# A change to a kernel

A Trainium2 kernel in raw Bass. Each change is traced through the code before it is run; then its result is given, and at the end why.

## The inputs

From the reference program:

~~~python
D_MODEL = 2048
BATCH = 1
SEQ = 256
DEPTH = 2
HEAD_DIM = 128
A_HEADS = 6
A_HALF = HEAD_DIM // 2
A_WIDTH = A_HEADS * HEAD_DIM
B_HEADS = 6
B_WIDTH = B_HEADS * HEAD_DIM
B_Q_RANK = 512
B_KV_RANK = 256
IDX_HEADS = 16
IDX_DIM = 64
TOPK_MAX = 256
C_GROUPS = 4
C_GROUP_DIM = 128
C_WIDTH = C_GROUPS * C_GROUP_DIM
CHUNK = 128
MIX_WIDTH = A_WIDTH + B_WIDTH + C_WIDTH
IN_SIZES = (A_WIDTH, A_WIDTH, A_WIDTH, B_Q_RANK, B_KV_RANK, IDX_DIM, IDX_HEADS, C_WIDTH, C_WIDTH)
IN_COLS = sum(IN_SIZES)
MEM_LEN = 256
X_HEADS = 4
X_DIM = 128
FFN_HIDDEN = ((-(-8 * D_MODEL // 3) + 255) // 256) * 256
REL_BUCKETS = 32
REL_MAX_DIST = 128
REL_HEADS = A_HEADS + B_HEADS
Q_BLOCK = 128
EPS = 1e-6
DEPTH_2 = 1
HEAD_DIM_2 = 64
N_Q_HEADS = D_MODEL // 128
N_KV_HEADS = 4
Q_PER_KV = N_Q_HEADS // N_KV_HEADS
ATTN_W = N_Q_HEADS * HEAD_DIM_2
KV_W = N_KV_HEADS * HEAD_DIM_2
WINDOW = 128
BLOCK = 128
SSM_W = D_MODEL // 2
GROUP = 16
N_GROUPS = SSM_W // GROUP
STATE = 64
NORM_EPS = 1e-6
def setup_inputs(seed=0):
    out = dict(first_inputs(seed))
    for name, value in second_inputs(seed + 1).items():
        if name != "x":
            out[name + "_2"] = value
    return out
def setup_inputs(seed=0):
    import zlib
    import numpy as np
    out = dict(_drawn_inputs(seed))
    spreads = {}
    factors = {'c_ln_g': 2.932,
     'c_ln_b': 6.368,
     'norm_w_2': 8.0,
     'q_norm_w_2': 8.0,
     'k_norm_w_2': 8.0,
     'sinks_2': 8.0,
     'A_re_2': 64.0,
     'A_im_2': 64.0,
     'log_dt_2': 64.0,
     'B_re_2': 64.0,
     'B_im_2': 64.0,
     'C_re_2': 64.0,
     'C_im_2': 64.0,
     'b_glu_2': 53.093}
    for name, (base, spread) in spreads.items():
        noise = np.random.default_rng([zlib.crc32(name.encode()), seed]).standard_normal(out[name].shape)
        drawn = base * np.exp(spread * noise) if base else spread * noise
        out[name] = __import__('jax').numpy.asarray(drawn.astype(out[name].dtype))
    for name, factor in factors.items():
        out[name] = (out[name] * factor).astype(out[name].dtype)
    return out
~~~

## The kernel

This version passes the check below. Parts that the changes do not touch are left out, as marked.

~~~python
import math
from contextlib import ExitStack
import concourse.bass as bass
import numpy as np
from concourse import mybir
F32 = mybir.dt.float32
F32R = mybir.dt.float32r
ALU = mybir.AluOpType
ACT = mybir.ActivationFunctionType
AX = mybir.AxisListType
P = 128
D = 2048
KD = D // P
T = 256
NT = T // P
L = 2
HA, HB, HX = 6, 6, 4
NIDX = 16
TOPK = 64
FF = 5632
# ... lines 21 to 25 left out
SLOTS = 4
# ... lines 27 to 31 left out
        self.units = kchunks // KU
        self.parity, self.turn = index % 2, index // 2
        self.end = unit + self.units
# ... lines 35 to 42 left out
NJ = FF // W
START = [(f"mem_{a}{l}", KD, W, form) for l in range(L) for a, form in (("k", "C"), ("v", "T"))]
MG, MU = plan(START)
LAYER = [("cq", KD, W, "T"), ("ckv", KD, 336, "T"), ("qk0", KD, W, "C"), ("qi0", 4, W, "C"), ("qi1", 4, W, "C"),
# ... lines 47 to 49 left out
MIXING = [name for name, *_ in LAYER]
# ... lines 51 to 57 left out
LG, LU = plan(LAYER)
# ... lines 59 to 82 left out
    units = [("unit", g, n) for g in groups for n in range(g.units)]
# ... lines 84 to 90 left out
def mixing_steps():
    ends, at = {}, 0
# ... lines 93 to 95 left out
    steps = [(ends[name] + (name not in ("ckv", "cu")), "out", name) for name in MIXING]
    steps += [(ends["cq"] + 2, "rs"), (ends["cq"] + 4, "rsb")]
    steps += [(ends["ckv"], "latents"), (ends["ckv"] + 3, "bq"), (ends["ckv"] + 3, "bkv")]
    at = ends["qi1"] + 2
# ... lines 100 to 102 left out
    for tag, at, pitch, late in (("b", ends["uv1"] + 2, 3, (1, 2, 3, 4)), ("a", ends["va1"] - 3, 2, (1, 2, 3, 4))):
# ... lines 104 to 112 left out
    if step in ("aL", "aT", "aV", "bL", "bT", "bV"):
        return [f"{step}{at[0]}"]
    if step in ("wL", "wT", "wV"):
# ... lines 116 to 132 left out
NCT = 8
def second_steps():
    steps = [(1, "head_rows"), (5, "head_turns")]
    for k in range(8):
        at = 6 + 2 * k
# ... lines 138 to 140 left out
    at, ends = 0, {}
    for name in names:
        at += SG[name].units
# ... lines 144 to 158 stand in the diff
SMIX = second_steps()
STURNS = [f"norm{q}" for q in range(4)] + [name for step in SMIX for name in turns_of(*step)]
STP = numbered(STURNS + ([] if len(STURNS) % 2 == 0 else ["end"]))
HIS = {n: i for i, n in enumerate(["bq", "bkv", "xV0", "xV1"] + [f"h{j}" for j in range(NJ)])}
COUNTS = {"unit": (LU, 48, MU), "acc": (LN // 2, 6, len(START) // 2), "turn": (NTP, 2, len(MTP)),
# ... lines 164 to 169 left out
class Pos:
    def __init__(self, layer, turn=None):
        self.layer, self.turn = layer, turn
    def n(self, kind, count):
        per, step, before = COUNTS[kind] if isinstance(kind, str) else (kind, 0, 0)
        if self.layer is None:
            return count
        value = self.layer * per + (before + count)
        return value if self.turn is None or not step else self.turn * step + value
# ... lines 179 to 193 left out
    _at += _n
NSC = _at
# ... lines 196 to 202 stand in the diff
        base = place[0]
        ctx.enter_context(nc.sbuf_tensor("arena", [P, (nc.sbuf_usable_end - base) // 4 - 16], F32))
        def at_offset(name, offset, shape, dt=F32):
            return nc.alloc_sbuf_tensor_at(name, shape, dt, offset=offset)
        def sb(name, shape, dt=F32):
            here = place[0]
# ... lines 209 to 227 left out
        bias = sb("bias", [P, HA + HB, T])
        ident = sb("ident", [P, P])
        mhalf = sb("mhalf", [P, 40])
        small = sb("small", [P, 384])
        spar = sb("spar", [P, NSC])
        ssm = sb("ssm", [P, 6, 32])
# ... lines 234 to 238 left out
        iota = sb("iota", [P, T])
# ... lines 240 to 244 left out
        r_at = place[0]
# ... lines 246 to 263 left out
        junk = at_offset("junk", r_at, [P, D])
        qxT = at_offset("qxT", r_at + 8192, [P, HX, T])
        sg = at_offset("sg", r_at, [P, NT, W])
# ... lines 267 to 272 stand in the diff
        oneh = at_offset("oneh", bias_at + 6144, [32, TOEP])
        relt = at_offset("relt", bias_at + 7680, [32, 12])
        memT = at_offset("memT", qp_at, [P, KD, T])
# ... lines 276 to 290 stand in the diff
        kT = at_offset("kT", r_at + 12288, [P, 4, T])
        vpad = at_offset("vpad", r_at + 16384, [P, NT, 4, 2, P])
# ... lines 293 to 300 stand in the diff
        zg = [at_offset(f"zg{n}", y_at + 4096 * n, [P, 4, T]) for n in range(2)]
# ... lines 302 to 307 left out
        sr = [at_offset(f"sr{n}", r_at + 4096 * n, [P, 4, T]) for n in range(2)]
        st = at_offset("st", r_at + 8192, [P, 4, T])
        bpad = [at_offset(f"bpad{n}", r_at + 12288 + 4096 * n, [P, 2, 4, P]) for n in range(2)]
# ... lines 311 to 316 left out
        def sem(name):
            return ctx.enter_context(nc.semaphore(name))
        raw_loaded = [sem(f"raw_loaded{s}") for s in range(SLOTS)]
# ... lines 320 to 394 left out
        ag_split = sem("ag_split")
# ... lines 396 to 403 stand in the diff
        ys_split = sem("ys_split")
# ... lines 405 to 426 left out
        one_, round_ = small[:, 248:249], small[:, 249:250]
        rsx = small[:, 250:252]
        lamp = small[:, 256:384].rearrange("p (a n) -> p a n", n=64)
        def flat(tensor):
            names = " ".join("abcd"[:len(tensor.shape) - 1])
            return tensor[tuple(slice(None) for _ in tensor.shape)].rearrange(f"p {names} -> p ({names})")
        def pcol(name, n=0):
            return par[:, PC[name].start + n:PC[name].start + n + 1]
        def take_turn(pe, pos, turn):
            pe.wait_ge(tp_read[turn % 2], pos.n("turn2", turn // 2 + 1))
            return tp[turn % 2]
        def see_turn(eng, pos, turn):
            eng.wait_ge(tp_full, pos.n("turn", turn + 1))
            return tp[turn % 2]
        def after_turn(eng, pos, turn):
            eng.wait_ge(tp_read[turn % 2], pos.n("turn2", turn // 2 + 2))
        def see_group(eng, pos, g):
            eng.wait_ge(unit_used, pos.n("unit", g.end + SLOTS))
            return (accC if g.form == "C" else acc)[g.parity]
        def after_group(eng, pos, g):
            eng.wait_ge(acc_read[g.parity], pos.n("acc", g.turn + 2))
# ... lines 448 to 452 left out
        ROUND = 1.5 * 2.0 ** 23
        PI_IN = 3.1415925
        HALF_IN = 0.49999997
# ... lines 456 to 492 left out
        def _(pe):
# ... lines 494 to 605 left out
            for layer in range(L):
# ... lines 607 to 742 left out
                def across(pos, j):
                    pe.wait_ge(gated, pos.n("gated", j + 1))
                    transposes(pos, LTP[f"h{j}"], [(c, t, hm[j % 2][:, t, c * P:(c + 1) * P])
                                                   for c in range(4) for t in range(NT)])
                def down(pos, j):
                    after_turn(pe, pos, LTP[f"h{j}"])
                    for n in range(4):
                        product(pos, LG[f"down{j}_{n}"], hTh, hTl)
                product(pos, LG["gate0"], xh, xl, unit_ready=ready)
                product(pos, LG["up0"], xh, xl)
                with pe.Fori(0, (NJ - 1) // 2) as turn:
                    here = Pos(layer, turn)
# ... lines 755 to 766 left out
            for step, *at in SMIX:
# ... lines 768 to 811 left out
                elif step == "inputs":
                    c = at[0]
                    pe.wait_ge(bc_loaded[c % 2], 16 * (c // 2 + 1))
                    if c == 0:
                        after_group(pe, pos, SG["u1"])
                    for m, part in enumerate(("re", "im")):
                        o = take_turn(pe, pos, STP[f"s{c}_{part}"])
                        for j in range(4):
                            last = nc.tensor.matmul(o[:, j, :], bpad[c % 2][:, m, j, :], uT[:, c, :],
                                                    start=True, stop=True)
                        last.then_inc(tp_full, 1)
# ... lines 823 to 828 stand in the diff
                            last = nc.tensor.matmul(o[:, 0, :], cpad[m][:, j * P:(j + 1) * P], sd[m][:, j, :],
# ... lines 830 to 842 left out
        class Splitter:
            LEAD = SLOTS - 1
            def __init__(self, split):
                self.split, self.next = split, 0
            def ahead(self, pos, g, limit=LU + SLOTS):
                while self.next < min(g.end + self.LEAD, limit):
                    self.split(pos, self.next)
                    self.next += 1
            def before(self, pos, g, n, limit):
                while self.next < min(g.unit + n + 1 + self.LEAD, limit):
                    self.split(pos, self.next)
                    self.next += 1
# ... lines 855 to 857 left out
        def _(act):
            def split(pos, u):
                s = u % SLOTS
                act.wait_ge(raw_loaded[s], pos.n("raw", 16 * (u // SLOTS + 1)))
                act.wait_ge(unit_used, pos.n("unit", u + 1))
                nc.scalar.activation(hi[s][:, :, :], raw[s][:, :, :], ACT.Copy).then_inc(hi_done, 1)
# ... lines 864 to 987 left out
            for layer in range(L):
# ... lines 989 to 994 left out
                for step, *at in MIX:
# ... lines 996 to 1041 left out
                    elif step == "ix":
# ... lines 1043 to 1048 left out
                        nc.scalar.activation(lg[n % 2][:, :, 0:P * (i + 1)], o[:, :, 0:P * (i + 1)], ACT.Relu,
                                             scale=float(64 ** -0.5)).then_inc(tp_read[LTP[f"ix{i}_{b}"] % 2], 1)
# ... lines 1051 to 1080 left out
                    elif step == "mix":
# ... lines 1082 to 1085 left out
                        else:
                            act.wait_ge(unit_used, pos.n("unit", LG["cu"].unit + 2 * n + 2 + SLOTS))
# ... lines 1088 to 1092 left out
                for i in range(NT):
                    act.wait_ge(max_ready, pos.n(14, 12 + i + 1))
                    o = see_turn(act, pos, LTP[f"xL{i}"])
                    for hd in range(HX):
                        last = nc.scalar.activation(xe[i][:, hd, :], o[:, hd, :], ACT.Exp, scale=rsx[:, i:i + 1],
                                                    bias=nmx[i][:, hd:hd + 1], accum_out=sm[i][:, hd:hd + 1])
                    last.then_inc(tp_read[LTP[f"xL{i}"] % 2], 1)
                for i in range(NT):
                    o = see_turn(act, pos, LTP[f"xT{i}"])
                    nc.scalar.activation(xz[i][:, :, :], o[:, :, :], ACT.Copy).then_inc(tp_read[LTP[f"xT{i}"] % 2], 1)
                    o = see_turn(act, pos, LTP[f"xV{i}"])
                    nc.scalar.activation(cqh[:, :, i * P:(i + 1) * P], o[:, :, 0:P], ACT.Copy).then_inc(x_hi, 1)
                squares_out(pos, 1, [LG[f"xo{n}"] for n in range(4)])
                raw_norm(pos, 2, "fpre", LTP, lambda c: pcol("f_pre_g", c), LG["gate0"])
                def gate(pos, j):
                    g = LG[f"gate{j}"]
                    units.ahead(pos, g)
                    a = see_group(act, pos, g)
                    if j:
                        act.wait_ge(gated, pos.n("gated", j))
                    else:
                        act.wait_ge(in_roots, pos.n("norm", 3 * NT))
                    for t in range(NT):
                        last = nc.scalar.activation(sg[:, t, :], a[:, t, :], ACT.Silu, scale=rs[:, t:t + 1])
                    last.then_inc(acc_read[g.parity], 1)
                def across(pos, j):
                    o = see_turn(act, pos, LTP[f"h{j}"])
# ... lines 1120 to 1133 stand in the diff
            pos = Pos(L)
            def ahead(name):
                units.ahead(pos, SG[name], SU)
            def read_out(name, out, func=ACT.Copy):
                g = SG[name]
                ahead(name)
                a = see_group(act, pos, g)
                nc.scalar.activation(out, a[:, :, :], func).then_inc(acc_read[g.parity], 1)
            norm(pos, 0, "norm", STP, lambda c: spar[:, SC["norm_w"].start + c:SC["norm_w"].start + c + 1], h,
                 SG["q0"])
            for n in range(2):
                read_out(f"q{n}", qt[:, :, n * W:(n + 1) * W])
            read_out("kv", kv[:, :, :])
            q_w, k_w = spar[:, SC["q_w"]], spar[:, SC["k_w"]]
            def w_exps(k):
                S = P * (k // 4 + 1)
                act.wait_ge(max_ready, pos.n(14, k + 1))
                for r in range(4):
# ... lines 1152 to 1157 stand in the diff
                elif step == "out":
                    name = at[0]
# ... lines 1160 to 1185 left out
                elif step == "head_turns":
                    for n in range(2):
                        o = see_turn(act, pos, STP[f"tq{n}"])
                        for m in range(2):
                            rows_ = slice(64 * m, 64 * m + 64)
                            last = nc.scalar.activation(QP[rows_, 4 * n:4 * n + 4, m, :], o[rows_, :, :], ACT.Copy,
                                                        scale=q_w[rows_, :])
                        last.then_inc(tp_read[STP[f"tq{n}"] % 2], 1)
                    o = see_turn(act, pos, STP["tk"])
                    nc.scalar.activation(kT[:, :, :], o[:, :, :], ACT.Copy, scale=k_w)\
                      .then_inc(tp_read[STP["tk"] % 2], 1)
                elif step == "wE":
                    w_exps(at[0])
                elif step == "wT":
# ... lines 1200 to 1202 left out
                    nc.scalar.activation(zg[k % 2][:, :, 0:S], o[:, :, 0:S], ACT.Copy)\
                      .then_inc(tp_read[STP[f"wT{k}"] % 2], 1)
                elif step == "wV":
                    k = at[0]
                    i, g = k // 4, k % 4
# ... lines 1208 to 1242 stand in the diff
                    act.wait_ge(skipped, NCT)
                    nc.scalar.activation(uT[:, half, :], uT[:, half, :], ACT.Gelu_apprx_tanh)
                    act.drain()
                    nc.scalar.activation(ysh[:, half, :], uT[:, half, :], ACT.Copy).then_inc(ys_hi, 1)
            b_glu = SC["b_glu"].start
            for n in range(2):
# ... lines 1249 to 1259 left out
                nc.scalar.activation(prh[:, 4 * n:4 * n + 4, :], sg2[:, :, :], ACT.Copy).then_inc(glu_hi, 1)
# ... lines 1261 to 1270 left out
        def _(dve):
            def split(pos, u):
                s = u % SLOTS
                dve.wait_ge(hi_done, pos.n("unit", u + 1))
                nc.vector.tensor_tensor(lo[s][:, :, :], raw[s][:, :, :], hi[s][:, :, :].bitcast(F32),
                                        ALU.subtract).then_inc(split_done, 1)
# ... lines 1277 to 1296 left out
            def branch_out(pos, k, groups, add=False):
                for n, g in enumerate(groups):
# ... lines 1299 to 1305 left out
                    part = y[:, :, n * W:(n + 1) * W]
# ... lines 1307 to 1448 left out
            for layer in range(L):
# ... lines 1450 to 1664 left out
                def across(pos, j):
                    dve.wait_ge(x_hi, pos.n("hi", HIS[f"h{j}"] + 1))
                    o = tp[LTP[f"h{j}"] % 2]
                    nc.vector.tensor_tensor(hTl[:, :, :], o[:, :, :], hTh[:, :, :].bitcast(F32), ALU.subtract)\
                      .then_inc(tp_read[LTP[f"h{j}"] % 2], 1)
                def gate(pos, j):
                    g = LG[f"up{j}"]
                    units.ahead(pos, g)
                    if j == 0:
                        nc.vector.memset(y[:, :, :], 0.0)
                        dve.wait_ge(in_roots, pos.n("norm", 3 * NT))
                    after_group(dve, pos, LG[f"gate{j}"])
                    a = see_group(dve, pos, g)
                    for t in range(NT):
                        last = nc.vector.scalar_tensor_tensor(hm[j % 2][:, t, :], a[:, t, :], rs[:, t:t + 1],
                                                              sg[:, t, :], ALU.mult, ALU.mult)
                    last.then_inc(acc_read[g.parity], 1)
                    dve.drain().then_inc(gated, 1)
                def down(pos, j):
                    for n in range(4):
                        g = LG[f"down{j}_{n}"]
                        units.ahead(pos, g)
                        a = see_group(dve, pos, g)
# ... lines 1688 to 1701 stand in the diff
            pos = Pos(L)
            def ahead(name):
                units.ahead(pos, SG[name], SU)
            dve.wait_ge(par2_loaded, 16)
            for q in range(4):
                add_quad(q, True)
            dve.drain()
# ... lines 1709 to 1715 stand in the diff
            sq = y[:, 0, :]
            nc.vector.tensor_tensor(sq, flat(qt), flat(qt), ALU.mult)
# ... lines 1718 to 1741 left out
            def w_max(k):
# ... lines 1743 to 1746 left out
                nc.vector.scalar_tensor_tensor(zg[k % 2][:, :, 0:S], o[:, :, 0:S], SCALE_A,
                                               window[:, T - S:T].unsqueeze(1).to_broadcast([P, 4, S]),
                                               ALU.mult, ALU.add).then_inc(tp_read[STP[f"wL{k}"] % 2], 1)
# ... lines 1750 to 1755 left out
                nc.vector.tensor_tensor(snk[k % 2], sinks_, mx[k % 2], ALU.subtract).then_inc(max_ready, 1)
            for step, *at in SMIX:
# ... lines 1758 to 1777 left out
                elif step == "out":
                    name = at[0]
                    n = int(name[-1])
                    if name in ("ag0", "ag1"):
# ... lines 1782 to 1785 left out
                        part = attnT[:, 4 * n:4 * n + 4, :]
                        nc.vector.tensor_tensor(part, part, sg2[:, :, :], ALU.mult).then_inc(ag_mul, 1)
# ... lines 1788 to 1791 left out
                    elif name in ("ap0", "ap1", "ap2", "ap3"):
                        g = SG[name]
                        after_group(dve, pos, SG[f"ga{n}"])
# ... lines 1795 to 1841 stand in the diff
                    for j, s in enumerate(range(4 * c, 4 * c + 4)):
                        for m in range(2):
                            nc.vector.tensor_tensor_scan(sr[m][:, j, :], ssm[:, 0, s:s + 1].to_broadcast([P, T]),
                                                         sd[m][:, j, :], 0.0, ALU.mult, ALU.add)
# ... lines 1846 to 1856 stand in the diff
                    nc.vector.tensor_tensor(sd[0][:, :, :], sd[0][:, :, :], st[:, :, :], ALU.subtract)
                    nc.vector.tensor_tensor(sd[1][:, :, :], sd[1][:, :, :], sr[1][:, :, :], ALU.add).then_inc(states, 1)
                elif step == "ys":
                    n = at[0]
                    half = slice(4 * n, 4 * n + 4)
# ... lines 1862 to 1864 left out
                elif step == "skip":
# ... lines 1866 to 1868 left out
                    nc.vector.scalar_tensor_tensor(uT[:, c, :], uT[:, c, :], spar[:, col:col + 1], o[:, 0, :],
                                                   ALU.mult, ALU.add).then_inc(tp_read[STP[f"s{c}_y"] % 2], 1)
                    dve.drain().then_inc(skipped, 1)
            for n in range(2):
# ... lines 1873 to 1889 left out
                nc.vector.tensor_tensor(prl[:, 4 * n:4 * n + 4, :], sg2[:, :, :], prh[:, 4 * n:4 * n + 4, :].bitcast(F32),
                                        ALU.subtract).then_inc(glu_split, 1)
            def merged_low(n):
                dve.wait_ge(mix_hi, pos.n(4, n + 1))
                nc.vector.tensor_tensor(xl[:, 4 * n:4 * n + 4, :], mixT[:, 4 * n:4 * n + 4, :],
                                        xh[:, 4 * n:4 * n + 4, :].bitcast(F32), ALU.subtract).then_inc(mix_split, 1)
            for n in range(4):
# ... lines 1897 to 1903 left out
                gate = gsv[:, 4 * n:4 * n + 4, :]
                nc.vector.tensor_tensor(gate, gate, a[:, :, :], ALU.mult).then_inc(acc_read[g.parity], 1)
                dve.drain()
                part = mixT[:, 4 * n:4 * n + 4, :]
                nc.vector.tensor_tensor(part, part, gate, ALU.add).then_inc(merged_done, 1)
            merged_low(3)
            for n in range(4):
# ... lines 1911 to 1913 left out
                part = h[:, :, n * W:(n + 1) * W]
                nc.vector.tensor_tensor(part, part, a[:, :, :], ALU.add).then_inc(acc_read[g.parity], 1)
        @block.gpsimd
        def _(pool):
# ... lines 1918 to 2010 left out
            pool.dma_start(sink[:, :], sinks.to_broadcast([P, NQ])).then_inc(sink_loaded, 16)
            nc.gpsimd.memset(window[:, :], 0.0)
            pool.drain()
            nc.gpsimd.affine_select(out=window[:, 0:P], in_=window[:, 0:P], compare_op=ALU.is_gt, fill=NEG, base=0,
                                    pattern=[[1, P]], channel_multiplier=-1)
            nc.gpsimd.affine_select(out=window[:, P:T], in_=window[:, P:T], compare_op=ALU.is_ge, fill=NEG, base=0,
                                    pattern=[[-1, P]], channel_multiplier=1).then_inc(window_ready, 1)
            nc.gpsimd.memset(flat(vpad), 0.0)
            nc.gpsimd.memset(flat(QP), 0.0)
            pool.wait_ge(q_squares, 1)
            roots(qrs, qss, 1.0 / 64, 40, q_roots)
def bucket_rows():
    n = np.maximum(T - 1 - np.arange(TOEP), 0)
# ... lines 2024 to 2069 left out
    return np.concatenate([cols[n] for n in PC], axis=1)
# ... lines 2071 to 2073 left out
    return np.concatenate([parts[n] for n in BR])
def second_blocks(a):
    w_in, at, blocks = a["w_in_2"], 0, {}
# ... lines 2077 to 2087 left out
def second_params(a):
    state = lambda v: np.asarray(v).reshape(32, P).T
    cols = {"norm_w": columns(a["norm_w_2"]), "mem_g": columns(a["mem_g"]), "q_w": np.tile(a["q_norm_w_2"], 2)[:, None],
            "k_w": np.tile(a["k_norm_w_2"], 2)[:, None], "b_glu": columns(a["b_glu_2"]),
            "skip": columns(a["D_skip_2"]), "A_re": state(a["A_re_2"]), "A_im": state(a["A_im_2"]),
            "log_dt": state(np.repeat(a["log_dt_2"], 64))}
    return np.concatenate([cols[n] for n in SC], axis=1)
def input_maps(a):
    out = np.zeros((NCT, P, 2, 4, P), np.float32)
    for m, b in enumerate((a["B_re_2"], a["B_im_2"])):
        for g in range(64):
            c, q = g // 8, g % 8
# ... lines 2100 to 2111 stand in the diff
    a = {n: np.asarray(v) for n, v in inputs.items()}
    stream = [units_of(a["x_wkv"][l][:, n].reshape(D, W), MG[f"mem_{'kv'[n]}{l}"]) for l in range(L) for n in range(2)]
    for l in range(L):
# ... lines 2115 to 2129 left out
        "b_pad": input_maps(a),
        "c_pack": output_maps(a),
    }
    arrays = {f"in_{n}": np.ascontiguousarray(v) for n, v in arrays.items()}
    nc = bacc.Bacc("TRN2", target_bir_lowering=False, num_devices=1)
    ins = [nc.dram_tensor(n, v.shape, F32, kind="ExternalInput").ap() for n, v in arrays.items()]
# ... lines 2136 to 2141 stand in the diff
~~~

## The check

Each version is built for the chip and then run in the instruction-level simulator with its race detector on. The run must end, and the outputs must be finite and agree with the reference within bounds. A version can fail by a data race, a semaphore race, a deadlock, NaN or inf, wrong values, a read of memory that it has not written, or a refusal by the build. The simulator fills memory that was never written with NaN and refuses most reads of bytes that still belong to an earlier tile.

## Change 1, to the kernel above

~~~diff
--- before.py
+++ after.py
@@ -144,15 +144,15 @@
         ends[name] = at
     steps = [(ends[name] + (3 if name == "ag0" else 1), "out", name) for name in names[:-1]] + \
         sorted(steps, key=lambda step: (step[0], step[-1] if len(step) == 3 else -1))
-    steps += [(23, "whole", 0), (23, "angles", 0), (24, "turns", 0), (25, "whole", 1)]
+    steps += [(0, "turns", 0), (24, "turns", 1)]
     pitch = 11.3
     for c in range(NCT):
-        scan = [(0, "inputs", c), (1, "back", c), (2, "maps", c), (2.8, "scan", c), (4, "forward", c), (5, "join", c),
+        scan = [(0, "inputs", c), (1, "back", c), (2.8, "scan", c), (4, "forward", c), (5, "join", c),
                 (7.2, "outputs", c), (7.9, "skip", c)]
         if c + 1 < NCT:
-            scan += [(5.2, "angles", c + 1), (7, "turns", c + 1)]
+            scan += [(8.1, "maps", c + 1)]
         if c + 2 < NCT:
-            scan += [(8.5, "whole", c + 2)]
+            scan += [(7, "turns", c + 2)]
         steps += [(25 + pitch * c + at * pitch / 8.2, *step) for at, *step in scan]
     steps += [(ends["gs2"] - 3, "ys", 0), (ends["gs2"] - 2.5, "ys", 1)]
     return woven([SG[name] for name in names], steps) + [("out", names[-1])]
@@ -196,7 +196,7 @@
 TOEP = 384
 NQ = 16
 def build(nc, stream, x, mem, params, rows, post_g, sparams, sinks, onehot, rel, b_pad, c_pack, out,
-          toep_scratch, mem_scratch):
+          toep_scratch, mem_scratch, turn_scratch, map_scratch):
     ctx = ExitStack()
     with ctx:
         place = [nc.sbuf_base + (-nc.sbuf_base) % 512]
@@ -267,6 +267,14 @@
         hm = [at_offset(f"hm{n}", r_at + 4096 * (1 + n), [P, NT, W]) for n in range(2)]
         rsb = sb("rsb", [P, T])
         rs_wide = sb("rs_wide", [P, NT, P])
+        made_at = r_at + 12288
+        turn_a = at_offset("turn_a", made_at, [P, 4, T])
+        turn_b = at_offset("turn_b", made_at + 4096, [P, 4, T])
+        made = [at_offset(f"made{n}", made_at + 8192 + 8192 * n, [P, 2, 4, T]) for n in range(2)]
+        craw = at_offset("craw", made_at + 8192, [P, 2, 4 * NCT, 32])
+        maps = at_offset("maps", made_at + 16384, [P, 2, 4 * NCT, 32])
+        ctmp = [at_offset(f"ctmp{n}", made_at + 4096 * n, [P, 4 * NCT, 32]) for n in range(2)]
+        assert made_at + 24576 <= place[0] + 4096
         hTh = at_offset("hTh", qp_at, [P, 4, T], F32R)
         hTl = at_offset("hTl", qp_at + 4096, [P, 4, T], F32R)
         toep = at_offset("toep", bias_at, [12, TOEP])
@@ -276,15 +284,15 @@
         memkv = at_offset("memkv", r_at + 8192, [P, L, 2, 4 * T])
         m_at = row_at
         uT = at_offset("uT", m_at, [P, NCT, T])
-        rotc = at_offset("rotc", m_at + 8192, [P, 4, T])
-        rots = at_offset("rots", m_at + 12288, [P, 4, T])
+        rotc = [at_offset("rotc0", m_at + 8192, [P, 4, T]), None]
+        rots = [at_offset("rots0", m_at + 12288, [P, 4, T]), None]
         sd = [at_offset(f"sd{n}", m_at + 16384 + 4096 * n, [P, 4, T]) for n in range(2)]
         window = at_offset("window", m_at + 24576, [P, T])
         sink = at_offset("sink", m_at + 25600, [P, NQ])
         QP = at_offset("QP", qp_at, [P, 8, 2, T])
         r_at = qp_at + 16384
-        turn_a = at_offset("turn_a", r_at + 20480, [P, 4, T])
-        turn_b = at_offset("turn_b", r_at + 41984, [P, 4, T])
+        rotc[1] = at_offset("rotc1", r_at + 20480, [P, 4, T])
+        rots[1] = at_offset("rots1", r_at + 41984, [P, 4, T])
         assert r_at + 41984 + 4096 <= nc.sbuf_usable_end - 64
         qt = at_offset("qt", r_at, [P, NT, NQ * 64])
         kv = at_offset("kv", r_at + 8192, [P, NT, W])
@@ -293,8 +301,6 @@
         attnT = at_offset("attnT", r_at + 24576, [P, 8, T])
         sg2 = at_offset("sg2", r_at + 32768, [P, 4, T])
         cpad = [at_offset(f"cpad{n}", r_at + 36864 + 2560 * n, [P, 5 * P]) for n in range(2)]
-        craw = at_offset("craw", m_at + 26240, [P, 2, 4, 32])
-        craw2 = at_offset("craw2", m_at + 25728, [P, 4, 32])
         sw = at_offset("sw", gpost_at, [P, 14, 32])
         angle_hi = at_offset("angle_hi", gpost_at + 2048, [P, 32], F32R)
         kdup = at_offset("kdup", y_at + 8192, [P, NT, 4, 2, 64])
@@ -396,8 +402,14 @@
         bc_loaded = [sem(f"bc_loaded{n}") for n in range(2)]
         whole = sem("whole")
         angles = sem("angles")
+        craw_loaded = sem("craw_loaded")
+        maps_made = sem("maps_made")
+        maps_stored = sem("maps_stored")
         maps_loaded = sem("maps_loaded")
+        maps_cleared = sem("maps_cleared")
         turned = sem("turned")
+        turns_stored = [sem(f"turns_stored{n}") for n in range(2)]
+        turns_loaded = [sem(f"turns_loaded{n}") for n in range(2)]
         states = sem("states")
         skipped = sem("skipped")
         ys_hi = sem("ys_hi")
@@ -823,6 +835,7 @@
                 elif step == "outputs":
                     c = at[0]
                     pe.wait_ge(states, c + 1)
+                    pe.wait_ge(maps_loaded, 32 * (c + 1))
                     o = take_turn(pe, pos, STP[f"s{c}_y"])
                     for j in range(4):
                         for m in range(2):
@@ -1120,14 +1133,60 @@
                     nc.scalar.activation(hTh[:, :, :], o[:, :, :], ACT.Copy).then_inc(x_hi, 1)
                 gate(pos, 0)
                 units.ahead(pos, LG["up0"])
-                with act.Fori(0, (NJ - 1) // 2) as turn:
-                    here = Pos(layer, turn)
-                    for j in (1, 2):
-                        gate(here, j)
-                        across(here, j - 1)
-                        units.ahead(here, LG[f"up{j}"])
-                        units.ahead(here, LG[f"down{j - 1}_3"])
-                units.next = LG[f"down{NJ - 2}_3"].end + units.LEAD
+                if layer < L - 1:
+                    with act.Fori(0, (NJ - 1) // 2) as turn:
+                        here = Pos(layer, turn)
+                        for j in (1, 2):
+                            gate(here, j)
+                            across(here, j - 1)
+                            units.ahead(here, LG[f"up{j}"])
+                            units.ahead(here, LG[f"down{j - 1}_3"])
+                    units.next = LG[f"down{NJ - 2}_3"].end + units.LEAD
+                else:
+                    act.dma_start(craw[:, :, :, :].rearrange("p m s w -> p (m s w)"), c_pack).then_inc(craw_loaded, 16)
+                    for j in range(1, NJ):
+                        c = j - 2
+                        makes = 0 <= c < NCT
+                        if makes:
+                            if c == 0:
+                                act.wait_ge(maps_made, 1)
+                            for half in range(2):
+                                units.before(pos, LG[f"gate{j}"], 2 * half, LU + SLOTS)
+                                act.drain()
+                                for b in range(2 * half, 2 * half + 2):
+                                    n = 4 * c + b
+                                    nc.scalar.activation(turn_a[:, b, :], iota[:, :], ACT.Copy, scale=ssm[:, 3, n:n + 1])
+                                    last = nc.scalar.activation(turn_b[:, b, :], iota[:, :], ACT.Identity,
+                                                                scale=ssm[:, 5, n:n + 1], bias=round_)
+                            last.then_inc(whole, 1)
+                        gate(pos, j)
+                        across(pos, j - 1)
+                        if makes:
+                            cos_, sin_ = made[c % 2][:, 0, :, :], made[c % 2][:, 1, :, :]
+                            units.before(pos, LG[f"up{j}"], 3, LU + SLOTS)
+                            act.wait_ge(angles, c + 1)
+                            if c == 1:
+                                act.wait_ge(maps_stored, 16)
+                            elif c > 1:
+                                act.wait_ge(turns_stored[c % 2], 16 * (c // 2))
+                            nc.scalar.activation(sin_, turn_a[:, :, :], ACT.Sin, scale=2 * math.pi)
+                            nc.scalar.activation(cos_, turn_a[:, :, :], ACT.Sin, scale=math.pi)
+                            units.before(pos, LG[f"up{j}"], 5, LU + SLOTS)
+                            act.drain()
+                            nc.scalar.activation(cos_, cos_, ACT.Square, scale=math.sqrt(2.0))
+                            act.drain()
+                            nc.scalar.activation(cos_, cos_, ACT.Identity, scale=-1.0, bias=one_).then_inc(turned, 1)
+                            units.before(pos, LG[f"up{j}"], 6, LU + SLOTS)
+                            act.wait_ge(turned, c + 1)
+                            act.dma_start(turn_scratch[c:c + 1, :, :, :].rearrange("c p m w -> (c p) (m w)"),
+                                          made[c % 2][:, :, :, :].rearrange("p m j t -> p (m j t)"))\
+                               .then_inc(turns_stored[c % 2], 16)
+                        units.ahead(pos, LG[f"up{j}"])
+                        units.ahead(pos, LG[f"down{j - 1}_3"])
+                        if j == 1:
+                            act.wait_ge(maps_made, 1)
+                            act.dma_start(map_scratch.rearrange("p m s w -> p (m s w)"),
+                                          maps[:, :, :, :].rearrange("p m s w -> p (m s w)")).then_inc(maps_stored, 16)
                 across(pos, NJ - 1)
                 squares_out(pos, 2, [LG[f"down{NJ - 1}_{n}"] for n in range(4)], added=True)
                 units.new_layer()
@@ -1152,6 +1211,10 @@
                     nc.scalar.activation(ze[k % 2][:, r, 0:S], zg[k % 2][:, r, 0:S], ACT.Exp,
                                          bias=nmx[k % 2][:, r:r + 1], accum_out=sm[k % 2][:, r:r + 1])
                 nc.scalar.activation(esk[k % 2], snk[k % 2], ACT.Exp).then_inc(exp_ready, 1)
+            def load_maps(c):
+                for m in range(2):
+                    act.dma_start(cpad[m][:, :].rearrange("p (j w) -> p j w", w=160)[:, :, 0:32],
+                                  map_scratch[:, m, 4 * c:4 * c + 4, :]).then_inc(maps_loaded, 16)
             for step, *at in SMIX:
                 if step == "unit":
                     units.before(pos, *at, SU)
@@ -1208,35 +1271,29 @@
                     o = see_turn(act, pos, STP[f"wV{k}"])
                     nc.scalar.activation(attnT[:, 2 * g:2 * g + 2, i * P:(i + 1) * P], o[:, 0:2, 0:P], ACT.Copy)\
                       .then_inc(tp_read[STP[f"wV{k}"] % 2], 1)
-                elif step == "whole":
-                    c = at[0]
-                    act.drain()
-                    for j in range(4):
-                        n = 4 * c + j
-                        nc.scalar.activation(turn_a[:, j, :], iota[:, :], ACT.Copy, scale=ssm[:, 3, n:n + 1])
-                        last = nc.scalar.activation(turn_b[:, j, :], iota[:, :], ACT.Identity,
-                                                    scale=ssm[:, 5, n:n + 1], bias=round_)
-                    last.then_inc(whole, 1)
-                    if c == 0:
-                        act.dma_start(flat(bpad[0]), b_pad[0:P, :]).then_inc(bc_loaded[0], 16)
                 elif step == "turns":
                     c = at[0]
-                    if c:
-                        act.wait_ge(states, c)
-                    act.dma_start(flat(craw), c_pack[c * P:(c + 1) * P, :]).then_inc(maps_loaded, 16)
-                    act.wait_ge(angles, c + 1)
-                    nc.scalar.activation(rots[:, :, :], turn_a[:, :, :], ACT.Sin, scale=2 * math.pi)
-                    nc.scalar.activation(rotc[:, :, :], turn_a[:, :, :], ACT.Sin, scale=math.pi)
-                    act.drain()
-                    nc.scalar.activation(rotc[:, :, :], rotc[:, :, :], ACT.Square, scale=math.sqrt(2.0))
-                    act.drain()
-                    nc.scalar.activation(rotc[:, :, :], rotc[:, :, :], ACT.Identity, scale=-1.0, bias=one_)\
-                      .then_inc(turned, 1)
-                    if c + 1 < NCT:
-                        if c:
-                            after_turn(act, pos, STP[f"s{c - 1}_im"])
-                        act.dma_start(flat(bpad[(c + 1) % 2]), b_pad[(c + 1) * P:(c + 2) * P, :])\
-                           .then_inc(bc_loaded[(c + 1) % 2], 16)
+                    if c >= 2:
+                        act.wait_ge(states, c - 1)
+                    act.wait_ge(turns_stored[c % 2], 16 * (c // 2 + 1))
+                    act.dma_start(flat(rotc[c % 2]), turn_scratch[c:c + 1, :, 0, :].rearrange("c p w -> (c p) w"))\
+                       .then_inc(turns_loaded[c % 2], 16)
+                    act.dma_start(flat(rots[c % 2]), turn_scratch[c:c + 1, :, 1, :].rearrange("c p w -> (c p) w"))\
+                       .then_inc(turns_loaded[c % 2], 16)
+                    if c == 0:
+                        act.wait_ge(maps_stored, 16)
+                        act.wait_ge(maps_cleared, 1)
+                        load_maps(0)
+                    elif c == 1:
+                        for b in range(2):
+                            act.dma_start(flat(bpad[b]), b_pad[b * P:(b + 1) * P, :]).then_inc(bc_loaded[b], 16)
+                    else:
+                        after_turn(act, pos, STP[f"s{c - 2}_im"])
+                        act.dma_start(flat(bpad[c % 2]), b_pad[c * P:(c + 1) * P, :]).then_inc(bc_loaded[c % 2], 16)
+                elif step == "maps":
+                    c = at[0]
+                    see_turn(act, pos, STP[f"s{c - 1}_y"])
+                    load_maps(c)
                 elif step == "ys":
                     n = at[0]
                     half = slice(4 * n, 4 * n + 4)
@@ -1688,14 +1745,57 @@
                         nc.vector.tensor_tensor(y[:, :, n * W:(n + 1) * W], y[:, :, n * W:(n + 1) * W], a[:, :, :],
                                                 ALU.add).then_inc(acc_read[g.parity], 1)
                 gate(pos, 0)
-                with dve.Fori(0, (NJ - 1) // 2) as turn:
-                    here = Pos(layer, turn)
-                    for j in (1, 2):
-                        units.ahead(here, LG[f"gate{j}"])
-                        across(here, j - 1)
-                        gate(here, j)
-                        down(here, j - 1)
-                units.next = LG[f"down{NJ - 2}_3"].end + units.LEAD
+                if layer < L - 1:
+                    with dve.Fori(0, (NJ - 1) // 2) as turn:
+                        here = Pos(layer, turn)
+                        for j in (1, 2):
+                            units.ahead(here, LG[f"gate{j}"])
+                            across(here, j - 1)
+                            gate(here, j)
+                            down(here, j - 1)
+                    units.next = LG[f"down{NJ - 2}_3"].end + units.LEAD
+                else:
+                    def make_maps(part):
+                        gain = [ssm[:, 1 + m, :].unsqueeze(2).to_broadcast([P, 4 * NCT, 32]) for m in range(2)]
+                        first, other = ctmp[0][:, :, :], ctmp[1][:, :, :]
+                        if part == 0:
+                            dve.wait_ge(craw_loaded, 16)
+                        dve.drain()
+                        if part < 4:
+                            m = part % 2
+                            nc.vector.tensor_tensor(ctmp[m][:, :, :], craw[:, m, :, :], gain[m if part < 2 else 1 - m],
+                                                    ALU.mult)
+                        if part == 1:
+                            dve.drain()
+                            nc.vector.tensor_tensor(maps[:, 0, :, :], first, other, ALU.subtract)
+                        if part == 4:
+                            nc.vector.scalar_tensor_tensor(maps[:, 1, :, :], first, -1.0, other, ALU.mult, ALU.subtract)\
+                              .then_inc(maps_made, 1)
+                    for j in range(1, NJ):
+                        c = j - 2
+                        g = LG[f"gate{j}"]
+                        if j == 1:
+                            for part in range(5):
+                                units.before(pos, g, part, LU + SLOTS)
+                                make_maps(part)
+                        elif c < NCT:
+                            units.before(pos, g, 3, LU + SLOTS)
+                            dve.wait_ge(whole, c + 1)
+                            nc.vector.scalar_tensor_tensor(turn_a[:, :, :], turn_b[:, :, :], ROUND, turn_a[:, :, :],
+                                                           ALU.subtract, ALU.subtract)
+                            units.before(pos, g, 4, LU + SLOTS)
+                            dve.drain()
+                            for b, s in enumerate(range(4 * c, 4 * c + 4)):
+                                nc.vector.scalar_tensor_tensor(turn_a[:, b, :], iota[:, :], ssm[:, 4, s:s + 1],
+                                                               turn_a[:, b, :], ALU.mult, ALU.subtract)
+                            units.before(pos, g, 5, LU + SLOTS)
+                            dve.drain()
+                            nc.vector.tensor_scalar(turn_a[:, :, :], turn_a[:, :, :], HALF_IN, -HALF_IN, ALU.min, ALU.max)\
+                              .then_inc(angles, 1)
+                        units.ahead(pos, g)
+                        across(pos, j - 1)
+                        gate(pos, j)
+                        down(pos, j - 1)
                 across(pos, NJ - 1)
                 branch_out(pos, 2, [LG[f"down{NJ - 1}_{n}"] for n in range(4)], add=True)
                 units.new_layer()
@@ -1709,7 +1809,8 @@
             norm(pos, 0, "norm", STP, lambda c: spar[:, SC["norm_w"].start + c:SC["norm_w"].start + c + 1], h,
                  SG["q0"])
             for m in range(2):
-                nc.vector.memset(cpad[m][:, :], 0.0)
+                last = nc.vector.memset(cpad[m][:, :], 0.0)
+            last.then_inc(maps_cleared, 1)
             ahead("q1")
             for name in ("q0", "q1"):
                 after_group(dve, pos, SG[name])
@@ -1795,47 +1896,20 @@
                         a = see_group(dve, pos, g)
                         nc.vector.tensor_tensor(mixT[:, 4 * n:4 * n + 4, :], sg2[:, :, :], a[:, :, :], ALU.mult)\
                           .then_inc(acc_read[g.parity], 1)
-                elif step == "maps":
-                    c = at[0]
-                    dve.wait_ge(maps_loaded, 16 * (c + 1))
-                    gain = [ssm[:, 1 + m, 4 * c:4 * c + 4].unsqueeze(2).to_broadcast([P, 4, 32]) for m in range(2)]
-                    diag = [cpad[m][:, :].rearrange("p (j w) -> p j w", w=160)[:, :, 0:32] for m in range(2)]
-                    tmp = [small[:, 256:384].rearrange("p (j w) -> p j w", w=32), craw2[:, :, :]]
-                    nc.vector.tensor_tensor(tmp[0], craw[:, 0, :, :], gain[0], ALU.mult)
-                    nc.vector.tensor_tensor(tmp[1], craw[:, 1, :, :], gain[1], ALU.mult)
-                    dve.drain()
-                    nc.vector.tensor_tensor(diag[0], tmp[0], tmp[1], ALU.subtract)
-                    dve.drain()
-                    nc.vector.tensor_tensor(tmp[0], craw[:, 0, :, :], gain[1], ALU.mult)
-                    nc.vector.tensor_tensor(tmp[1], craw[:, 1, :, :], gain[0], ALU.mult)
-                    dve.drain()
-                    nc.vector.scalar_tensor_tensor(diag[1], tmp[0], -1.0, tmp[1], ALU.mult, ALU.subtract)
                 elif step == "back":
                     c = at[0]
-                    dve.wait_ge(turned, c + 1)
+                    dve.wait_ge(turns_loaded[c % 2], 32 * (c // 2 + 1))
                     o = see_turn(dve, pos, STP[f"s{c}_re"])
-                    nc.vector.tensor_tensor(sd[0][:, :, :], o[:, :, :], rotc[:, :, :], ALU.mult)
-                    nc.vector.tensor_tensor(sr[0][:, :, :], o[:, :, :], rots[:, :, :], ALU.mult)\
+                    nc.vector.tensor_tensor(sd[0][:, :, :], o[:, :, :], rotc[c % 2][:, :, :], ALU.mult)
+                    nc.vector.tensor_tensor(sr[0][:, :, :], o[:, :, :], rots[c % 2][:, :, :], ALU.mult)\
                       .then_inc(tp_read[STP[f"s{c}_re"] % 2], 1)
                     o = see_turn(dve, pos, STP[f"s{c}_im"])
-                    nc.vector.tensor_tensor(sd[1][:, :, :], o[:, :, :], rotc[:, :, :], ALU.mult)
-                    nc.vector.tensor_tensor(st[:, :, :], o[:, :, :], rots[:, :, :], ALU.mult)\
+                    nc.vector.tensor_tensor(sd[1][:, :, :], o[:, :, :], rotc[c % 2][:, :, :], ALU.mult)
+                    nc.vector.tensor_tensor(st[:, :, :], o[:, :, :], rots[c % 2][:, :, :], ALU.mult)\
                       .then_inc(tp_read[STP[f"s{c}_im"] % 2], 1)
                     dve.drain()
                     nc.vector.tensor_tensor(sd[0][:, :, :], sd[0][:, :, :], st[:, :, :], ALU.add)
                     nc.vector.tensor_tensor(sd[1][:, :, :], sd[1][:, :, :], sr[0][:, :, :], ALU.subtract)
-                elif step == "angles":
-                    c = at[0]
-                    dve.wait_ge(whole, c + 1)
-                    nc.vector.scalar_tensor_tensor(turn_a[:, :, :], turn_b[:, :, :], ROUND, turn_a[:, :, :],
-                                                   ALU.subtract, ALU.subtract)
-                    dve.drain()
-                    for j, s in enumerate(range(4 * c, 4 * c + 4)):
-                        nc.vector.scalar_tensor_tensor(turn_a[:, j, :], iota[:, :], ssm[:, 4, s:s + 1],
-                                                       turn_a[:, j, :], ALU.mult, ALU.subtract)
-                    dve.drain()
-                    nc.vector.tensor_scalar(turn_a[:, :, :], turn_a[:, :, :], HALF_IN, -HALF_IN, ALU.min, ALU.max)\
-                      .then_inc(angles, 1)
                 elif step == "scan":
                     c = at[0]
                     dve.drain()
@@ -1846,11 +1920,11 @@
                     dve.drain()
                 elif step == "forward":
                     c = at[0]
-                    nc.vector.tensor_tensor(sd[0][:, :, :], sr[0][:, :, :], rotc[:, :, :], ALU.mult)
-                    nc.vector.tensor_tensor(sd[1][:, :, :], sr[0][:, :, :], rots[:, :, :], ALU.mult)
-                    nc.vector.tensor_tensor(st[:, :, :], sr[1][:, :, :], rots[:, :, :], ALU.mult)
+                    nc.vector.tensor_tensor(sd[0][:, :, :], sr[0][:, :, :], rotc[c % 2][:, :, :], ALU.mult)
+                    nc.vector.tensor_tensor(sd[1][:, :, :], sr[0][:, :, :], rots[c % 2][:, :, :], ALU.mult)
+                    nc.vector.tensor_tensor(st[:, :, :], sr[1][:, :, :], rots[c % 2][:, :, :], ALU.mult)
                     dve.drain()
-                    nc.vector.tensor_tensor(sr[1][:, :, :], sr[1][:, :, :], rotc[:, :, :], ALU.mult)
+                    nc.vector.tensor_tensor(sr[1][:, :, :], sr[1][:, :, :], rotc[c % 2][:, :, :], ALU.mult)
                 elif step == "join":
                     c = at[0]
                     dve.drain()
@@ -2100,12 +2174,12 @@
             out[c, 16 * q:16 * q + 16, m, q // 2, 64 * (q % 2):64 * (q % 2) + 64] = b[g].T
     return out.reshape(NCT * P, -1)
 def output_maps(a):
-    out = np.zeros((NCT, P, 2, 4, 32), np.float32)
+    out = np.zeros((P, 2, NCT, 4, 32), np.float32)
     for m, w in enumerate((a["C_re_2"], a["C_im_2"])):
         for g in range(64):
             c, q = g // 8, g % 8
-            out[c, 64 * (q % 2):64 * (q % 2) + 64, m, q // 2, 16 * (q % 2):16 * (q % 2) + 16] = w[g].T
-    return out.reshape(NCT * P, -1)
+            out[64 * (q % 2):64 * (q % 2) + 64, m, c, q // 2, 16 * (q % 2):16 * (q % 2) + 16] = w[g].T
+    return out.reshape(P, -1)
 def kernel(**inputs):
     from concourse import bacc
     from concourse.bass_utils import run_bass_kernel_spmd
@@ -2136,6 +2210,8 @@
     out = nc.dram_tensor("out", (T, D), F32, kind="ExternalOutput").ap()
     toep_scratch = nc.dram_tensor("toep_scratch", (P * 12 * TOEP,), F32, kind="Internal").ap()
     mem_scratch = nc.dram_tensor("mem_scratch", (L, P, 2 * 4 * T), F32, kind="Internal").ap()
-    build(nc, *ins, out, toep_scratch, mem_scratch)
+    turn_scratch = nc.dram_tensor("turn_scratch", (NCT, P, 2, 4 * T), F32, kind="Internal").ap()
+    map_scratch = nc.dram_tensor("map_scratch", (P, 2, 4 * NCT, 32), F32, kind="Internal").ap()
+    build(nc, *ins, out, toep_scratch, mem_scratch, turn_scratch, map_scratch)
     result = run_bass_kernel_spmd(nc, [arrays], core_ids=[0])
     return result.results[0]["out"].reshape(1, T, D)
~~~

### Trace

1. The hunks in order:
- `second_steps`: "whole" and "angles" go, "turns" 0 moves to position 0, "turns" 1 goes to 24, "maps" c+1 to 8.1, "turns" c+2 to 7.
- `build` arguments: two DRAM scratches.
- FFN-time tiles at `made_at = r_at + 12288`: `turn_a`, `turn_b`, `made[2]`, `craw`, `maps`, `ctmp[2]`.
- Second-part tiles: `rotc`, `rots` become pairs; the old `craw`, `craw2` go.
- Semaphores: `craw_loaded`, `maps_made`, `maps_stored`, `maps_cleared`, `turns_stored[2]`, `turns_loaded[2]`.
- PE: wait on `maps_loaded`.
- ACT: unrolled FFN of the last layer; `load_maps`; new "turns" and "maps".
- DVE: unrolled FFN with `make_maps` and angles; `maps_cleared`; "maps" and "angles" removed; pair indices in "back" and "forward".
- Host: `output_maps` layout; DRAM tensors.

2. Sizes. `[P,4,T]` is 4096 bytes, `[P,2,4,T]` is 8192, `[P,2,32,32]` is 8192 and `[P,32,32]` is 4096. So `ctmp` = `turn_a`/`turn_b`, `craw` = `made[0]`, `maps` = `made[1]`. With the FFN's `r_at` called R, `made[0]` is R+20480..R+28672 and `made[1]` is R+28672..R+36864. `sg` and `hm` end at R+12288, clear of them. Host order p, m, c, j, 32 flattens to 2048 columns and matches `craw`'s (m, s, w) with s = 4c+j.

3. `make_maps`. Part 0: product of C_re and gain 0. Part 1: product of C_im and gain 1, drain, `maps[0]` = difference. Part 2 drains and overwrites `ctmp[0]` with C_re times gain 1; part 3 does C_im times gain 0; part 4 drains and gives -first - other. These are the removed formulas. `maps_made` rises on the last one, and `maps[0]` was drained before.

4. FFN aliases. NJ = 5632/512 = 11, so j = 1..10 and c = j-2 = -1..8; `makes` holds for c = 0..7, all eight chunks. At c = 0 ACT has waited `maps_made` 1, so `ctmp` and `craw` are free. At c = 1 `act.wait_ge(maps_stored, 16)` frees `made[1]`. At c = 2 the wait is `turns_stored[0]` 16; at c = 3 `turns_stored[1]` 16; at c = 6 and 7 each waits 48, three stores. `turn_a` for c+1 is written by ACT after its own Sin reads and a drain, and DVE's reads of chunk c ended before `angles` c+1. This closes inside the FFN.

5. Can the unrolled loop deadlock? 24 units per j (COUNTS steps 48 per two) fit 8+8+4*2. ACT's `before(gate, 2)` splits through gate.unit+5 and needs units used through gate.unit+1. DVE had split through gate.unit+2 with the previous `down`'s lead. `whole` then rises without anything from DVE of this trip. DVE's `before(g, 3)` needs hi of gate.unit+6, which ACT splits in `gate(pos, j)` right after. DVE raises `angles` before `across` and `gate`; ACT waits on it after both of its own, and neither needs DVE's later work of that j. `before(up, 6)` needs up.unit+5 used; DVE's `gate(j)` leads `units.ahead(up)`. No cycle appears.

6. Second part, pair slots. "turns" 0: loads after `turns_stored[0]` 16, two DMAs, `turns_loaded[0]` 32. "back" waits `32 * (c // 2 + 1)`: 32 for c = 0, 64 for c = 2, 128 for c = 6. Slot reuse: c = 2 waits `states` 1, raised after chunk 0's "forward" and "join". The next pair is issued only then, and DVE had already taken the previous full count, so the Trainium skill's (DMA) warning about two DMAs in flight meeting one wait does not bite. c = 7 waits `states` 6 and `turns_stored[1]` 64.

7. `bpad`: "turns" 1 at 24 loads both before "inputs" 0 at 25. For c = 2 `after_turn(s0_im)` means DVE read a turn that PE wrote after using `bpad[0]`. Counts 16*(c//2+1) match.

8. `cpad`: both memsets precede `maps_cleared`, which ACT waits for. Columns 160j..160j+31 are loaded and the read slice 128j puts them at 32j. PE waits 32, 64, ... 256; "maps" c waits for `s{c-1}_y` full, so PE has read the old blocks. Closed.

9. `rotc[1]`, at second base S = `qp_at + 16384` plus 20480, lies on the second half of `vpad` (S+16384..S+24576). The removed "whole" 0 wrote that address at 23. "turns" 1 now writes it at 24, later than that. The exact wV7 position is in lines left out, but moving later does not expose an earlier read. `rots[1]` begins where `cpad` ends, S+41984.

10. Who writes `ssm`, `round_`, `one_` before the FFN? Those lines are left out. `sw` sits on `gpost_at`, which suits either a start before the layers or the second part, so this stays unresolved. Whether `rotc[0]` is free from position 0 also depends on lines left out.

11. Last stores. Which wait covers chunk 6's read of `made[0]` and chunk 7's read of `made[1]`? Each raises `turns_stored` to 64. Inside the FFN nobody waits for 64. The only such waits are "turns" 6 and 7 in SMIX, both after position 60. Meanwhile the second part reuses memory: `nc.gpsimd.memset(flat(vpad), 0.0)`, `kT`, then `attnT` from wV0. The DMA page of the Trainium skill says only the full completion count shows a DMA has finished; the ACT queue's order gives these writes nothing.

12. Do those tiles overlap `made`? `hTh`/`hTl` at `qp_at`..+8192 are live beside `sg`, `hm` and `made`, so `qp_at` is at most R-8192 or beyond `made`'s end. The assertion compares the end with `place[0] + 4096`; `qp_at` likely lies below R. If R is `qp_at` + 8192 to +16384, then S-R is 8192 to 0. At 8192, `made[0]` is S+12288..S+20480, on `kT` and `vpad`. At 4096 it is S+16384..S+24576, exactly `vpad`, and `made[1]` is `attnT`. At 0 it is S+20480..S+28672, again on `vpad`. The exact base is in lines left out, but each of these placements collides.

13. Could the Pool memset be ordered through an unseen wait? Pool lines are not in the diff and cannot name `turns_stored`, a new semaphore. ACT itself passes to the second part with no 64 seen, so no semaphore chain from ACT carries the stores' completion. The early waits of 16 cover chunks 0 and 1 only. In time the stores probably end during j = 10, but nothing states it.

14. Weighing. Arithmetic, slot counts and progress close. The open fault is the reading DMA of the last two stores against later writers of the same SBUF bytes, very likely overlapping and unordered. The readiness of `ssm` is a second, lesser risk. The forecast is a data race, with doubt left by the hidden base addresses.

Verdict before the run: it fails with a data race (chance of passing: 42 in 100).

### Result

The version failed with a data race.

~~~text
RaceCondition: Single-core race (core 0)
WRITE(vpad_137) without proper synchronization with prior op READ(made0_111) that updates turns_stored0 to 64, but this WRITE only waited on turns_stored0 >= 48. The prior op is SDMA packets on HWDGE queue of Activation (qActDynamicHW) engines 0,1,2,3,4,5,6,7,8,9,10,11,12,13,14,15 (#17 on engine 0).
Prior Instruction I-16833 : ACT DMACopy wait:S[turned]>=7 out=[dt.float32@turn_scratch_set+1572864:[[2048, 128], [1, 2048]]] in=[dt.float32@made0_111_set:[[2048, 128], [1, 2048]]] queue=qActDynamicHW mode=Copy oob_is_err=True cce_op=AluOpType.bypass single_packet=False ant_dge_precooked=True  update:S[turns_stored0]+=16
Current Instruction I-22132 :  PL Memset out=[dt.float32@vpad_137_set:[[2048, 128], [1, 2048]]] mode=Const constant=0 
~~~

## Trying a fix

Step 11 found it. The message's READ(made0_111) raising turns_stored0 to 64 is chunk 6's store; the Pool memset of vpad_137 knows only >= 48, ACT's wait for reusing made[0]. Pool, ACT and DVE each need both final counts, 64, before reusing this memory.

~~~diff
--- before.py
+++ after.py
@@ -1194,4 +1194,6 @@
             def ahead(name):
                 units.ahead(pos, SG[name], SU)
+            for n in range(2):
+                act.wait_ge(turns_stored[n], 16 * (NCT // 2))
             def read_out(name, out, func=ACT.Copy):
                 g = SG[name]
@@ -1804,4 +1806,6 @@
                 units.ahead(pos, SG[name], SU)
             dve.wait_ge(par2_loaded, 16)
+            for n in range(2):
+                dve.wait_ge(turns_stored[n], 16 * (NCT // 2))
             for q in range(4):
                 add_quad(q, True)
@@ -2090,4 +2094,6 @@
             nc.gpsimd.affine_select(out=window[:, P:T], in_=window[:, P:T], compare_op=ALU.is_ge, fill=NEG, base=0,
                                     pattern=[[-1, P]], channel_multiplier=1).then_inc(window_ready, 1)
+            for n in range(2):
+                pool.wait_ge(turns_stored[n], 16 * (NCT // 2))
             nc.gpsimd.memset(flat(vpad), 0.0)
             nc.gpsimd.memset(flat(QP), 0.0)
~~~

Four stores per parity give 64, so each wait covers every store, and all eight are issued before ACT leaves the FFN. None of them needs later work of Pool or DVE, so no cycle arises. What remains is risk the first fault may hide: rotc[0] loaded at position 0, the early values of ssm, and overlaps resting on left-out bases. Passing is more likely than not. Chance of passing: 66 in 100.

The patched version passed the check.

The run confirms that the full counts close the reported pair; the patched version was not run on a chip. It cures the fault: Pool now waits for the last store before it clears `vpad`. "Pool, ACT and DVE each need both final counts" is shown only for Pool and slot 0; the rest leans on left-out bases, and no run tests it alone. DVE's wait also holds back `add_quad` and the norm; whether a later place would do rests on left-out bases and on what those two write.

## Why change 1 failed

The deciding rule is on the Trainium skill's DMA page: only the full semaphore count shows completion, so a wait that guards the reuse of a slot says nothing of the store issued after it. Before the change there was no such store: ACT made the tables in `rotc` and `rots` in the second part, and no DMA read them out of SBUF. A chip has the same hazard and could store zeros as rotation values; how often the timing would allow it is not run.

The trace in hindsight. The trace's forecast was right, and step 11 decided it. Step 12 inferred the overlap from possible bases, because `r_at = place[0]` is printed without the value of `place[0]` and the line that sets `qp_at` is left out; the message confirms `made0` against `vpad`. Step 13's timing of the stores was a guess. Step 10 rested on left-out lines; the patched version changes nothing about `ssm`, `round_` or `rotc[0]` and passes, which settles those doubts for this check.

To carry over. When a change adds DMA stores out of double-buffered SBUF tiles, count the increments of the last store on each slot, and find a wait for that full count ahead of every engine's next write to those bytes, under whatever name: in that engine's own stream, or in another's that then raises a semaphore the writer waits for. Waits that only guard slot reuse stop one store short.
